# A change to a kernel

A Trainium2 kernel in raw Bass. Each change is traced through the code before it is run; then its result is given, and at the end why.

## The inputs

From the reference program:

~~~python
D_MODEL = 2048
BATCH = 1
SEQ = 256
DEPTH = 1
HEAD_DIM = 128
N_HEADS_TOTAL = D_MODEL // HEAD_DIM
N_HEADS_A = N_HEADS_TOTAL // 2
N_HEADS_B = N_HEADS_TOTAL - N_HEADS_A
DIFF_QK_DIM = HEAD_DIM // 2
WIDTH_A = N_HEADS_A * HEAD_DIM
WIDTH_B = N_HEADS_B * HEAD_DIM
MIX_WIDTH = WIDTH_A + WIDTH_B
IN_PROJ_WIDTH = 3 * WIDTH_A + 3 * WIDTH_B
DILATED_PATTERNS = ((128, 1), (512, 4), (2048, 16))
D_FF = -(-8 * D_MODEL // (3 * 256)) * 256
ROPE_THETA = 10000.0
RMS_EPS = 1e-6
Q_BLOCK = 128
MLSTM_HEADS = 8
MLSTM_QK_DIM = 128
MLSTM_V_DIM = 256
MLSTM_QK_WIDTH = MLSTM_HEADS * MLSTM_QK_DIM
MLSTM_V_WIDTH = MLSTM_HEADS * MLSTM_V_DIM
CHUNK = 64
CONV_WIDTH = D_MODEL
CONV_GROUPS = 16
CONV_K = 3
EPS = 1e-6
SPLIT_WIDTHS = (
    MLSTM_QK_WIDTH, MLSTM_QK_WIDTH,
    MLSTM_V_WIDTH, MLSTM_V_WIDTH, MLSTM_V_WIDTH,
    MLSTM_HEADS, MLSTM_HEADS,
    CONV_WIDTH, CONV_WIDTH, CONV_WIDTH, CONV_WIDTH,
    D_MODEL, D_MODEL,
)
IN_WIDTH = sum(SPLIT_WIDTHS)
def setup_inputs(seed=0):
    out = dict(first_inputs(seed))
    for name, value in second_inputs(seed + 1).items():
        if name != "x":
            out[name + "_2"] = value
    return out
def setup_inputs(seed=0):
    import zlib
    import numpy as np
    out = dict(_drawn_inputs(seed))
    spreads = {}
    factors = {'g_pre_attn': 3.55,
     'g_out_a': 4.558,
     'lambda_q1': 4.378,
     'lambda_k1': 8.0,
     'lambda_q2': 200.0,
     'g_subln_b': 6.363,
     'g_post_attn': 3.449,
     'g_pre_ffn': 2.77,
     'g_post_ffn': 3.972,
     'norm1_w_2': 6.491,
     'b_ada_2': 5.319,
     'headnorm_w_2': 200.0,
     'lambda_k2': 3.005}
    for name, (base, spread) in spreads.items():
        noise = np.random.default_rng([zlib.crc32(name.encode()), seed]).standard_normal(out[name].shape)
        drawn = base * np.exp(spread * noise) if base else spread * noise
        out[name] = __import__('jax').numpy.asarray(drawn.astype(out[name].dtype))
    for name, factor in factors.items():
        out[name] = (out[name] * factor).astype(out[name].dtype)
    return out
~~~

## The kernel

This version passes the check below. Parts that the changes do not touch are left out, as marked.

~~~python
import math
from collections import namedtuple
from contextlib import ExitStack
import numpy as np
import concourse.bass as bass
from concourse import mybir
F32 = mybir.dt.float32
F32R = mybir.dt.float32r
I32 = mybir.dt.int32
ALU = mybir.AluOpType
ACT = mybir.ActivationFunctionType
AX = mybir.AxisListType
RADD = bass.bass_isa.ReduceOp.add
P = 128
D = 2048
S = 256
NT = S // P
NK = D // P
HD = 128
# ... lines 20 to 33 left out
RAWS = 4
# ... lines 35 to 38 left out
MOD_AT = (48, 96)
# ... lines 40 to 53 left out
EARLY = 4
DIRECT = (0, 1, 2, 3)
DIRECT_PAIRS = 6
# ... lines 57 to 60 left out
def first_half(h):
    if h < 8 * EARLY:
        n, g = divmod(h, EARLY)
    else:
        g, n = divmod(h, 8)
    return g, n, n == 0, n == 7
def first_bank(g):
    return 2 * g if g < EARLY else 2 * (g % 2)
def is_direct(h):
    if h >= 8 * EARLY:
        return False
    g, n, *_ = first_half(h)
    return g in DIRECT and n < DIRECT_PAIRS
# ... lines 74 to 78 left out
def qk_turn_at(h, off):
    for i, at in enumerate(QK_TURN_AT):
        if h - off in at:
            return i, at.index(h - off)
    return None
def v_at(h):
    g, r = divmod(h - EVAC, 8)
    return V_GROUPS.index(g) if r == 0 and g in V_GROUPS else None
def unit_at(h, off):
    n, r = divmod(h - UNITS_AT - off, 4)
# ... lines 89 to 97 left out
def source_of(g):
    if g < CONV:
        return "w_in_2", 512 * g
    if g < O_AT:
        j, t = divmod(g - CONV, 4)
# ... lines 103 to 112 left out
def left_at(h):
    g, n = divmod(h - EVAC, 8)
    return g if n == 0 and 0 <= g < GROUPS_2 else None
def head_at(h, off):
    n, r = divmod(h - 44 - off, 12)
    return n if r == 0 and 0 <= n < MH else None
def conv_at(h, off):
    j, r = divmod(h - off - (8 * (CONV + 3) + EVAC), 32)
    return 4 * j + r // 2 if 0 <= j < 4 and r % 2 == 0 and r < 8 else None
def conv_turn_at(h):
    j, r = divmod(h - 1 - (8 * (CONV + 3) + EVAC), 32)
    return (j, r) if 0 <= j < 4 and r < 16 else None
SPLIT = (1, 2)
TURNS = [[(n, (u,)) for u in range(NT) for n in range(first)] + [(n, (0, 1)) for n in range(first, 8)] for first in SPLIT]
# ... lines 127 to 135 left out
def quarter_at(h, first, off):
    n, r = divmod(h - off - 8 * first, 8)
    return n if r == 0 and 0 <= n < 4 else None
class Section:
    def __init__(self, plan, name, body, n_iter, groups=0):
        self.name, self.body, self.n_iter, self.groups = name, body, n_iter, groups
        self.leads_direct = name in ("ffn", "second")
        self.n_chunks = len(body)
        self.n_halves = 2 * sum(kind == "W" for kind, *_ in body)
        self.n_ada = sum(kind == "A" for kind, *_ in body)
        assert self.n_chunks % RAWS == 0 and self.n_halves % HLS == 0
        self.chunk0, self.half0, self.ada0, self.group0 = plan.chunks, plan.halves, plan.ada, plan.groups
        self.items, half, ada = [], 0, 0
        slot_gain = [0] * RAWS
        for j, (kind, *what) in enumerate(body):
            slot = j % RAWS
            slot_gain[slot] += 16
            self.items.append(dict(kind=kind, what=what, slot=slot, j=j, half=half, ada=ada,
                                   landed=slot_gain[slot]))
            if kind == "W":
                half += 2
            else:
                ada += 1
        self.slot_gain = slot_gain
        self.landed0 = list(plan.landed)
        self.before = list(plan.last)
        n = n_iter
        plan.chunks += n * self.n_chunks
        plan.halves += n * self.n_halves
        plan.ada += n * self.n_ada
        plan.groups += n * groups
        for s in range(RAWS):
            plan.landed[s] += n * slot_gain[s]
        plan.last = [self.freed(self.items[j], n - 1) for j in range(self.n_chunks - RAWS, self.n_chunks)]
    def freed(self, it, i):
# ... lines 171 to 177 stand in the diff
    def ada_chunk(self, i, off=0):
        return self.ada0 + i * self.n_ada + off
    def group(self, i, off=0):
        return self.group0 + i * self.groups + off
    def landed(self, i, it):
        return self.landed0[it["slot"]] + i * self.slot_gain[it["slot"]] + it["landed"]
    def slot_free(self, i, it):
        j = it["j"] - RAWS
        if j >= 0:
            return self.freed(self.items[j], i)
        if isinstance(i, int) and i == 0:
            return self.before[it["j"]]
        return self.freed(self.items[self.n_chunks + j], i - 1)
class Plan:
    def __init__(self):
        self.chunks = self.halves = self.ada = self.groups = 0
        self.landed = [0] * RAWS
        self.last = [None] * RAWS
def first_body():
    body = [("A",)] * 4
    for n in range(8):
        ahead = [("A",)] * (2 if n < 7 else 0)
        if n == 0:
            body += [("W", 0)] + ahead + [("W", 1)] + ahead
            continue
        if n == 6:
            body += ahead + [("W", 2 * n), ("W", 2 * n + 1)] + ahead
            continue
        body += ahead + [("W", 2 * n)] + ahead + [("W", 2 * n + 1)]
    for c in range(16, 64):
        body.append(("W", c))
        body += [("A",)] * ADA_BEHIND.count(c)
    return body
def ffn_body():
    body = []
    for c in range(11 * NK // 2):
        body.append(("W", c // 8, 2 * (c % 8)))
        if 5 * c // 11 != 5 * (c + 1) // 11 or c in (1, 3, 40, 42):
            body.append(("A",))
    return body
def down_body():
    body = []
    for k in range(NKF):
        body.append(("W", k))
        if k < 36 and k % 3:
            body.append(("A",))
    return body
def make_plan():
# ... lines 226 to 229 left out
    add("first", first_body(), 1)
    add("ffn", ffn_body(), 1)
    add("down", down_body(), 1)
    add("second", [("W", g, k) for g in range(GROUPS_2) for k in range(0, NK, 4)], 1, groups=GROUPS_2)
    assert plan.ada == ADA_CHUNKS
    return secs
def turned_at(h):
    g, part = divmod(h - 22, 16)
    return (g, part) if 0 <= g < 11 else None
def build(nc, x, c_rows, pos_cols, smalls, lambda_q1, lambda_k1, lambda_q2, lambda_k2,
# ... lines 240 to 243 left out
    with ctx:
# ... lines 245 to 250 left out
        RAW = sb("RAW", [P, RAWS, 2048])
        HI = sb("HI", [P, HLS, 1024], F32R)
# ... lines 253 to 255 left out
        X = sb("X", [P, NT, D])
# ... lines 257 to 268 left out
        READ = sb("READ", [P, 8 * EARLY])
# ... lines 270 to 274 left out
        mod_dram = nc.dram_tensor("mod_rows", [1, len(GATE_AT) * D], F32, kind="Internal").ap()
# ... lines 276 to 285 left out
        SQG = SMALL[:, 48:56].rearrange("p (u g) -> p u g", u=NT)
        B_IF = SMALL[0:2 * MH, 176:177]
        GATE_COL = SMALL[:, 184:216]
        def region(at, *shape):
            n = int(np.prod(shape))
            assert at + n <= RF, (at, shape)
            v = R[:, at:at + n]
            if len(shape) == 2:
                return v.rearrange("p (a b) -> p a b", a=shape[0])
            if len(shape) == 3:
                return v.rearrange("p (a b c) -> p a b c", a=shape[0], b=shape[1])
            return v
        XN = region(0, NT, D)
        HT = region(4096, 4, 2 * S)
        JUNK = region(6144, 2048)
        C_ROW_2 = region(13312, 2048)
        ANG = region(16640, NT, 96)
        ANK = region(16832, NT, 96)
        LAMV = region(17120, 4, 64)
        LAMJ = region(17376, 64)
# ... lines 306 to 312 stand in the diff
        MTB = region(8192, NH, S)
        GGA = region(10240, 2048)
        QKY = [region(12288 + 1024 * n, NT, 512) for n in range(2)]
        ROT = region(14336, 2, 512)
        JUNKW = region(14336, 2, 512)
        PX = region(15360, 4, 256)
        PU = [[region(15360 + 768 * b + 384 * m, 384) for m in range(2)] for b in range(2)]
        PT = region(16384, 8, 384)
        MASKA = region(19456, 384)
        MASKB = region(19840, 384)
        COS = region(20224, NT, 96)
        SIN = region(20416, NT, 96)
        OCB = region(20608, 2, HD)
        ONES_SQUARE = region(20608, P)
        C_IN = region(13312, 2048)[0:1, :]
        OCA = [region(14336 + 256 * n, NT, HD) for n in range(4)]
        GG = region(17024, 2048)
        YG = region(0, NT, D)
        FT = region(0, NKF, S)
        FG = region(11264, 2, 1024)
# ... lines 333 to 358 left out
        names = """small_in c_in x_in x_in_1 ms_0 root_0 rstd_0 xn_0 mixc_ready c_silu c_spread cact_ready attn_in pos_in mask_in cs_done angles_done lam_ready
            ada_step gate_ready gate_out c_2_in mod_ready first_rows hi_ready lo_ready half_used group_out
# ... lines 361 to 368 left out
            ha_ready hat_ready gates_sig merged merge_t mt_ready rows_2 sq_2 x_normf normf_in out_ready last_ready out_done""".split()
        landed = [sem(f"landed{i}") for i in range(RAWS)]
        bias_in = [sem(f"bias_in{i}") for i in range(4)]
        s = namedtuple("Semaphores", names)(*[sem(n) for n in names])
        def wait(eng, which, value):
            if isinstance(value, int) and value <= 0:
                return
            eng.wait_ge(which, value)
        def chain(eng, which):
            count = [0]
            def link(ins):
                count[0] += 1
                ins.then_inc(which, 1)
                eng.wait_ge(which, count[0])
            return link
        FIRST_W = [it for it in secs["first"].items if it["kind"] == "W"]
        BIAS4 = BIAS[:].rearrange("p a b -> p (a b)").rearrange("p (a b) -> p a b", a=4)
        def turned_to(t, n, us):
            if t == 1 and us == (0,):
                return PS[:, 2 + n, 0:256].rearrange("p (k t) -> p k t", t=P)
# ... lines 389 to 401 stand in the diff
            return secs["second"].group(0, g) + 1
        def stationary(g, n):
            if g == PROJ_A:
                return QK2[:, n % 2, 512 * (n // 2):512 * (n // 2) + 512].rearrange("p (k t) -> p k t", t=S)
            return YT[:, 2 * n:2 * n + 2, :]
        block = ctx.enter_context(nc.Block())
        @block.sync
        def _(sp):
            def load(sec, it, chunk):
                sp.dma_start(RAW[:, it["slot"], :], chunk).then_inc(landed[it["slot"]], 16)
            def ada_dma(sec, it):
                load(sec, it, w_mod[ADA_ORDER[sec.ada_chunk(0, it["ada"])]])
# ... lines 414 to 420 stand in the diff
                slot_wait(sec, it)
                if it["kind"] == "A":
                    ada_dma(sec, it)
                    if it["j"] == 0:
                        for u in range(NT):
                            sp.dma_start(X[:, u, :], x[0, u * P:(u + 1) * P, :]).then_inc((s.x_in, s.x_in_1)[u], 16)
                    continue
                load(sec, it, w_first[it["what"][0]])
            sec = secs["ffn"]
            for it in sec.items:
                slot_wait(sec, it)
                if it["kind"] == "A":
                    ada_dma(sec, it)
                    continue
                load(sec, it, w_ffn[it["half"] // 2])
            sec = secs["down"]
            for it in sec.items:
                slot_wait(sec, it)
                if it["kind"] == "A":
                    ada_dma(sec, it)
                    continue
                load(sec, it, w_down[it["what"][0]])
            sp.wait_ge(s.ada_step, ADA_OF_C)
            sec = secs["second"]
            for it in sec.items:
                g, k = it["what"]
                _, at = source_of(g)
                if k == 0 and g < PROJ_B:
                    if g >= 4:
                        sp.wait_ge(s.group_out, left(g - 4))
                    sp.dma_start(BIAS4[:, g % 4, :], b_in_2[0:1, at:at + 512].to_broadcast([P, 512]))\
# ... lines 452 to 454 left out
            for n, (u, cols) in enumerate(((0, slice(0, 1024)), (0, slice(1024, 2048)), (1, slice(0, 512)), (1, slice(512, 1280)))):
                sp.wait_ge(s.out_ready, n + 1)
                sp.dma_start(out[0, u * P:(u + 1) * P, cols], X[:, u, cols]).then_inc(s.out_done, 16)
            sp.wait_ge(s.out_done, 80)
        @block.gpsimd
        def _(pool):
            def gate_rows(n, rows):
                v = mod_dram[:, n * D:(n + 1) * D]
# ... lines 463 to 465 left out
                pool.dma_start(rows, v.to_broadcast([P, D])).then_inc(s.gg_in, 16)
            pool.wait_ge(s.half_used, 26)
# ... lines 468 to 474 left out
            pool.dma_start(C_ROW_2, c_rows[1:2, :].to_broadcast([P, D])).then_inc(s.c_2_in, 16)
            gate_rows(1, GG)
            pool.wait_ge(s.post_done, 8)
            pool.dma_start(MASKM, k_mask_m).then_inc(s.m_in, 16)
            pool.dma_start(WIF, w_gates.rearrange("p (k n) -> p k n", k=NK)).then_inc(s.m_in, 16)
            pool.dma_start(B_IF, b_gates).then_inc(s.m_in, 16)
            pool.wait_ge(s.if_ready, 1)
            pool.dma_start(ROWF, ROWG[MH:2 * MH, :]).then_inc(s.f_rows, 16)
            pool.wait_ge(s.sum_m, 1)
            pool.dma_start(max_dram, ROWM).then_inc(s.max_out, 16)
            pool.wait_ge(s.max_out, 16)
            for n in range(MH):
                pool.dma_start(MAXB[:, n, :], max_dram[n:n + 1, :].to_broadcast([P, S])).then_inc(s.max_in, 16)
            pool.wait_ge(s.hat_ready, 4)
            gate_rows(2, GG2)
            pool.dma_start(NORMF, normf_w_2[None, :].to_broadcast([P, D])).then_inc(s.normf_in, 16)
        @block.scalar
        def _(act):
            link = chain(act, s.act_chain)
            def hi_half(sec, i, it, hf):
                h = sec.half(i, it["half"] + hf)
                if hf == 0:
# ... lines 497 to 504 stand in the diff
            def group_evac(g):
                q, sec = g % 2, secs["ffn"]
                act.wait_ge(s.half_used, sec.half(0, 16 * (g + 1)))
                wait(act, s.f_t, g - 1)
                act.activation(FG[:, q, :].rearrange("p (u n) -> p u n", u=NT),
                               PS[:, 4 * q:4 * q + 4:2, :], ACT.Silu).then_inc(s.f_silu, 1)
            def down_halves():
                sec = secs["down"]
                for it in sec.items:
                    if it["kind"] != "W":
                        continue
                    k = it["what"][0]
                    act.wait_ge(s.half_used, secs["ffn"].half(0, 160 + k + 1) if k < 4 else sec.half(0, it["half"]) - 6)
                    act.wait_ge(s.f_t, k // 4 + 1)
                    act.activation(XH[:, k % 4, :], FT[:, k, :], ACT.Copy).then_inc(s.xs_hi, 1)
                    for hf in range(2):
                        if k == 1 and hf == 1:
                            group_evac(10)
                        hi_half(sec, 0, it, hf)
# ... lines 524 to 539 left out
            def modulate_rows(t, n, us):
# ... lines 541 to 544 left out
                if n >= 4:
                    act.wait_ge(s.x_ready, PARTS_BEFORE + turn_no(t, n - 4, 1))
                    act.wait_ge(s.half_used, secs[("ffn", "second")[t]].half(0, 2))
                for kk in range(2):
                    k = 2 * n + kk
                    m = act.activation(modulated(n, us)[:, kk, :], turned_to(t, n, us)[:, kk, :], ACT.Identity,
                                       bias=MOD[:, MOD_AT[t] + k:MOD_AT[t] + k + 1], scale=SCALE[:, k:k + 1])
                m.then_inc(s.pair_out, 1)
            def turned_high(t, n, us):
                act.wait_ge(s.pair_out, turn_no(t, n, us[0]))
                act.activation(XH[:, 2 * n:2 * n + 2, positions_of(us)], modulated(n, us), ACT.Copy).then_inc(s.xh_ready, 1)
# ... lines 556 to 558 left out
            def first_hi(sec, h):
                later = [it for it in sec.items if it["kind"] == "W"]
# ... lines 561 to 569 left out
            for n in range(2):
                act.wait_ge(s.c_spread, n + 1)
                m = act.activation(C_ROW[:, 1024 * n:1024 * n + 1024], PS[:, 2 * n:2 * n + 2, :].rearrange("p b n -> p (b n)"), ACT.Copy)
# ... lines 573 to 582 left out
            act.activation(XN[:, 1, :], X[:, 1, :], ACT.Copy, scale=RSTD[:, 1:2]).then_inc(s.rows_normed, 1)
            for b in range(4):
                act.wait_ge(s.src_t, b + 1)
                act.activation(XT[:, 4 * b:4 * b + 4, :], PS[:, 2 * b:2 * b + 2, :].rearrange("p b (k t) -> p (b k) t", t=S),
                               ACT.Copy).then_inc(s.xt_out, 1)
# ... lines 588 to 594 left out
            sec = secs["first"]
            def x_pair(n):
# ... lines 597 to 601 left out
                act.activation(XH[:, 2 * n:2 * n + 2, :], XT[:, 2 * n:2 * n + 2, :], ACT.Copy).then_inc(s.xh_ready, 1)
            def v_evac(i):
                g = V_GROUPS[i]
                act.wait_ge(s.half_used, 8 * g + 8)
                at = 1024 * (i < 2) + 512 * (i % 2)
                act.activation(VO[:, :, at:at + 512], PS[:, first_bank(g):first_bank(g) + 2, :], ACT.Copy).then_inc(s.v_out, 1)
            def qk_evac(i, t):
                act.wait_ge(s.qk_t, 2 * i + t + 1)
                scale = 1.0 if i % 2 else -float(QKD if i < 4 else HD) ** -0.5
                act.activation(QT[i][:, 2 * t:2 * t + 2, :], PS[:, qk_turn_bank(i, t), :].rearrange("p (k t) -> p k t", t=S), ACT.Copy,
# ... lines 612 to 618 left out
            def unit_pt(n):
                act.wait_ge(s.pt_t, n + 1)
                wait(act, s.pv_done, n - 1)
                act.activation(PT[:, 6 + n % 2, :], PS[:, 6, 0:384], ACT.Copy).then_inc(s.pt_ready, 1)
            def unit_out(n):
                act.wait_ge(s.pv_done, n + 1)
                act.wait_ge(s.r_ready, n + 1)
                at = 1024 + n * HD
                for u in range(NT):
                    m = act.activation(VO[:, u, at:at + HD], PS[:, 7, u * HD:u * HD + HD], ACT.Copy, scale=RB(n, 0)[:, u:u + 1])
# ... lines 629 to 640 left out
            def dilated_pt(i):
                act.wait_ge(s.pt_t, NH + i + 1)
                act.wait_ge(s.pv_done, NH)
                act.activation(PT[:, i, :], PS[:, 6, 0:384], ACT.Copy).then_inc(s.pt_ready, 1)
            def dilated_out(i):
                act.wait_ge(s.pv_done, NH + i + 1)
                act.wait_ge(s.r_ready, NH + i + 1)
                for u in range(NT):
                    m = act.activation(VO[:, u, i * HD:i * HD + HD], PS[:, 7, u * HD:u * HD + HD], ACT.Copy, scale=RA0(i)[:, u:u + 1])
# ... lines 650 to 660 left out
            def head_norm(n, slots):
                act.wait_ge(s.mix_rstd, n + 1)
                for slot in slots:
                    at = slot * HD
                    for u in range(NT):
                        v = VO[:, u, at:at + HD]
                        m = act.activation(v, v, ACT.Copy, scale=HROOT[:, 16 * u + slot:16 * u + slot + 1])
                m.then_inc(s.mix_ready, 1)
            def mtb_evac(t):
                act.wait_ge(s.mix_t, t + 1)
                act.activation(MTB[:, 2 * t:2 * t + 2, :], PS[:, 4, :].rearrange("p (k t) -> p k t", t=S), ACT.Copy,
                               scale=MIXC[:, 1:2]).then_inc(s.mtb_ready, 1)
            def mixb_hi(t):
                act.wait_ge(s.half_used, 88 + 4 + t + 1)
                act.wait_ge(s.mtb_ready, t + 1)
                act.activation(XH[:, 8 + 2 * t:10 + 2 * t, :], MTB[:, 2 * t:2 * t + 2, :], ACT.Copy).then_inc(s.xh_ready, 1)
            def mixa_hi(b):
                act.wait_ge(s.half_used, 88 + 2 * b + 2)
                act.wait_ge(s.mix_t, 5 + b)
                act.activation(XH[:, 4 * b:4 * b + 4, :], PS[:, 4:6, :].rearrange("p b (k t) -> p (b k) t", t=S), ACT.Copy,
                               scale=MIXC[:, 0:1]).then_inc(s.xh_ready, 1)
            def part_evac():
                act.wait_ge(s.half_used, 100)
                act.activation(PART, PS[:, 0:2, :], ACT.Copy).then_inc(s.part_out, 1)
            def out_squares(n, g, src, used, us=range(NT)):
                if g == 0:
                    act.wait_ge(s.y0_ready, 1)
                wait(act, s.wo_sq, 2 * n)
                for u in us:
                    if g == 3 and u == 0:
                        act.wait_ge(s.first_rows, 1)
                    else:
                        act.wait_ge(s.half_used, used)
# ... lines 694 to 742 left out
            for h in range(sec.n_halves + 4):
                if 96 <= h < 100:
                    mixb_hi(h - 96)
                if h == 0:
                    hi_half(sec, 0, FIRST_W[0], 0)
                    hi_half(sec, 0, FIRST_W[0], 1)
                if h < 8 * EARLY and h % EARLY == 0:
                    x_pair(h // EARLY)
                if 2 <= h < sec.n_halves:
                    hi_half(sec, 0, FIRST_W[h // 2], h % 2)
# ... lines 753 to 757 left out
            def to_ffn():
                sec = secs["ffn"]
# ... lines 760 to 778 left out
            def to_second():
                sec, end = secs["second"], secs["down"].half(1, 0)
# ... lines 781 to 789 left out
                act.wait_ge(s.half_used, end)
# ... lines 791 to 811 left out
            sec = secs["ffn"]
            for it in sec.items:
                if it["kind"] != "W":
                    continue
                g = it["what"][0]
                for hf in range(2):
                    h = it["half"] + hf
                    if h in (7, 9, 11, 13, 15):
                        modulate(0, (h - 1) // 2, (0, 1))
                    if h >= 4:
                        hi_half(sec, 0, it, hf)
                    at = h % 16
                    if g and at == 3:
# ... lines 825 to 830 left out
            sec = secs["second"]
# ... lines 832 to 842 left out
            def conv_last_tap(k):
                act.wait_ge(s.conv_t, k // 4 + 1)
                wait(act, s.conv_ready, k - 1)
                act.activation(CONV_Y[:, k % 2, :], UCT[:, k % 4, :], ACT.Copy, scale=COL[:, 80 + k:81 + k]).then_inc(s.conv_y, 1)
# ... lines 847 to 865 left out
            def gate_sigmoid(g):
                act.wait_ge(s.group_out, left(g))
                at = 2048 + 512 * (g - GATE_B) if g < GATE_A else 512 * (g - GATE_A)
                v = GAB[:, :, at:at + 512]
                act.activation(v, v, ACT.Sigmoid).then_inc(s.gates_sig, 1)
            def last_merged_out():
                act.wait_ge(s.merge_t, 1)
                act.activation(YT[:, 12:16, :], PS[:, 4:6, :].rearrange("p b (k t) -> p (b k) t", t=S),
                               ACT.Copy).then_inc(s.mt_ready, 1)
            def row_squares(i, us=range(NT)):
                for u in us:
                    act.wait_ge(s.rows_2, i + 1 + u * (i == 3))
                    wait(act, s.sq_2, 2 * i + u)
                    act.activation(JUNK2, X[:, u, 512 * i:512 * i + 512], ACT.Square, accum_out=SQ2[:, u, i:i + 1])\
                       .then_inc(s.sq_2, 1)
            def split_pair_hi(g, n):
                act.wait_ge(s.half_used, sec.half(0, 8 * (g - 1) + n + 1))
                if g == PROJ_B:
                    act.wait_ge(s.conv_ready, 2 * n + 2)
                elif g == PROJ_A:
                    act.wait_ge(s.hat_ready, n // 2 + 1)
                    for k in (2 * n, 2 * n + 1):
                        m = act.activation(XH[:, k, :], HAT(k), ACT.Copy, scale=COL2[:, k:k + 1])
# ... lines 889 to 892 left out
                act.activation(XH[:, 2 * n:2 * n + 2, :], stationary(g, n), ACT.Copy).then_inc(s.xh_ready, 1)
            def beside(h):
                if h == 4:
                    act.wait_ge(s.m_in, 48)
                    act.activation(WIFH[:], WIF, ACT.Copy).then_inc(s.wif_hi, 1)
# ... lines 898 to 922 left out
            for h in range(HALVES_2 + EVAC):
                g, n = divmod(h, 8)
# ... lines 925 to 939 left out
            act.activation(v, v, ACT.Copy, scale=RSTD[:, 1:2]).then_inc(s.last_ready, 1)
# ... lines 941 to 943 left out
        def _(pe):
            def products(ready, slot, slot_k, bank_of, first, last, rows=range(NT)):
                pe.wait_ge(s.hi_ready, ready)
                for u in rows:
                    xh, xl = (v[:, slot_k, u * P:(u + 1) * P] for v in (XH, XL))
                    for x in (xh, xl):
                        for cc in range(2):
                            pe.matmul(PS[:, bank_of(u, cc), :], x, by_turns(HI[:, slot, cc * 512:(cc + 1) * 512]),
                                      start=first and x is xh, stop=False)
                pe.wait_ge(s.lo_ready, ready)
                for u in rows:
                    for cc in range(2):
                        m = pe.matmul(PS[:, bank_of(u, cc), :], XH[:, slot_k, u * P:(u + 1) * P],
                                      by_turns(LO[:, slot, cc * 512:(cc + 1) * 512]), start=False, stop=last)
                return m
            def narrow_high(sec, h, n, bank, start, us):
                pe.wait_ge(s.hi_ready, sec.half(0, h) + 1)
                for kk in range(2):
                    hi = by_turns(HI[:, h % HLS, kk * 512:(kk + 1) * 512])
                    for u in us:
                        rows = slice(u * P, (u + 1) * P)
                        pe.matmul(PS[:, bank + u, :], XH[:, 2 * n + kk, rows], hi, start=start and kk == 0, stop=False)
                        pe.matmul(PS[:, bank + u, :], XL[:, 2 * n + kk, rows], hi, start=False, stop=False)
            def narrow_low(sec, h, n, bank, stop, us):
                pe.wait_ge(s.lo_ready, sec.half(0, h) + 1)
                for kk in range(2):
                    lo = by_turns(LO[:, h % HLS, kk * 512:(kk + 1) * 512])
                    for u in us:
                        m = pe.matmul(PS[:, bank + u, :], XH[:, 2 * n + kk, u * P:(u + 1) * P], lo, start=False,
                                      stop=stop and kk == 1)
                if 1 in us:
                    m.then_inc(s.half_used, 1)
                return m
            def narrow(sec, h, n, bank, start, stop, us=range(NT)):
# ... lines 978 to 988 stand in the diff
                sec = secs["down"]
                bank = lambda hf: lambda u, cc: 4 * u + 2 * hf + cc
                for k in range(2):
                    pe.wait_ge(s.xs_lo, k + 1)
                    for hf in range(2):
                        products(sec.half(0, 2 * k + hf) + 1, 2 * k + hf, k, bank(hf), k == 0, False, (1,))
                pe.wait_ge(s.f_ready, 11)
                for k in range(2):
                    for hf in range(2):
                        products(sec.half(0, 2 * k + hf) + 1, 2 * k + hf, k, bank(hf), k == 0, False, (0,)).then_inc(s.half_used, 1)
                for it in sec.items:
                    if it["kind"] != "W" or it["what"][0] < 2:
                        continue
                    k = it["what"][0]
                    pe.wait_ge(s.xs_lo, k + 1)
                    if k == NKF - 2:
                        pe.wait_ge(s.xs_lo, NKF)
                        for u in range(NT):
                            for n in range(4):
                                h = it["half"] + n
                                m = products(sec.half(0, h) + 1, h % HLS, (k + n // 2) % 4, bank(n % 2), False, n >= 2, (u,))
                                if u == 1:
                                    m.then_inc(s.half_used, 1)
# ... lines 1012 to 1014 left out
                    for hf in range(2):
                        h = it["half"] + hf
                        products(sec.half(0, h) + 1, h % HLS, k % 4, bank(hf), False, False).then_inc(s.half_used, 1)
            def turn(u, k):
                at = (k % 2) * S + u * P
                return pe.transpose(PS[:, k // 2, at:at + P], XN[:, u, k * P:(k + 1) * P], IDENT[:])
            def turn_pair(t, n, us, rows):
# ... lines 1022 to 1024 left out
                for kk in range(2):
                    for i, u in enumerate(us):
                        m = pe.transpose(turned_to(t, n, us)[:, kk, i * P:(i + 1) * P], XN[:, u, (2 * n + kk) * P:(2 * n + kk + 1) * P],
# ... lines 1028 to 1057 left out
            def bank_7_free():
                wait(pe, s.o_done, used[0])
            sec = secs["first"]
            def qk_turn(i, t):
# ... lines 1062 to 1064 left out
                wait(pe, s.qt_ready, 2 * i + t if i < 4 else 0)
                for kk in range(2):
                    for u in range(NT):
                        cols = slice((2 * t + kk) * P, (2 * t + kk + 1) * P)
                        m = pe.transpose(PS[:, qk_turn_bank(i, t), kk * S + u * P:kk * S + (u + 1) * P], QKY[i % 2][:, u, cols], IDENT[:])
                m.then_inc(s.qk_t, 1)
            def unit_score(n):
# ... lines 1072 to 1074 left out
                wait(pe, s.neg_ready, n)
# ... lines 1076 to 1081 left out
            def unit_turn(n):
                pe.wait_ge(s.attn_ready, n + 1)
                pe.wait_ge(s.qt_ready, 8)
                wait(pe, s.pt_ready, n)
# ... lines 1086 to 1088 left out
            def unit_pv(n):
                at = 1024 + n * HD
# ... lines 1091 to 1094 left out
                for u in range(NT):
                    for kk in range(u + 1):
                        m = pe.matmul(PS[:, 7, u * HD:(u + 1) * HD], PT[:, 6 + n % 2, (u + kk) * P:(u + kk + 1) * P],
                                      VO[:, kk, at:at + HD], start=kk == 0, stop=kk == u, skip_group_check=True)
# ... lines 1099 to 1108 left out
            def dilated_turn(i):
                pe.wait_ge(s.exp_done, 32 + 2 * i + 2)
                pe.wait_ge(s.pt_ready, NH + i)
                for u in range(NT):
                    for kk in range(u + 1):
                        m = pe.transpose(PS[:, 6, (u + kk) * P:(u + kk + 1) * P], PX[:, 2 * i % 4 + u, kk * P:(kk + 1) * P], IDENT[:])
                m.then_inc(s.pt_t, 1)
            def dilated_pv(i):
                at = i * HD
# ... lines 1118 to 1121 left out
                for u in range(NT):
                    for kk in range(u + 1):
                        m = pe.matmul(PS[:, 7, u * HD:(u + 1) * HD], PT[:, i, (u + kk) * P:(u + kk + 1) * P], VO[:, kk, at:at + HD],
                                      start=kk == 0, stop=kk == u, skip_group_check=True)
                m.then_inc(s.pv_done, 1)
            def mixb_turn(t):
                pe.wait_ge(s.mix_ready, t + 1)
                pe.wait_ge(s.neg_ready, NH)
                wait(pe, s.mtb_ready, t)
                for kk in range(2):
                    at = 1024 + (2 * t + kk) * HD
                    for u in range(NT):
                        m = pe.transpose(PS[:, 4, kk * S + u * P:kk * S + (u + 1) * P], VO[:, u, at:at + HD], IDENT[:])
                m.then_inc(s.mix_t, 1)
            def mixa_turn(b):
# ... lines 1137 to 1141 left out
                for kk in range(4):
                    for u in range(NT):
                        m = pe.transpose(PS[:, 4 + kk // 2, kk % 2 * S + u * P:kk % 2 * S + (u + 1) * P],
                                         VO[:, u, (4 * b + kk) * HD:(4 * b + kk + 1) * HD], IDENT[:])
# ... lines 1146 to 1167 left out
            for h in range(sec.n_halves):
                if h < 96:
                    g, n, start, stop = first_half(h)
                    bank = first_bank(g)
                    if start and g >= EARLY:
                        before = g - 4 if g < 6 else g - 2
                        if before in QK_GROUPS:
                            pe.wait_ge(s.qk_out, QK_GROUPS.index(before) + 1)
                            if before in QK_GROUPS[4:]:
                                pe.wait_ge(s.qt_ready, 2 * QK_GROUPS.index(before) + 2)
                        else:
                            pe.wait_ge(s.v_out, V_GROUPS.index(before) + 1)
                    if start and g == 5:
                        pe.wait_ge(s.qt_ready, 6)
                    if g == 0:
                        pe.wait_ge(s.xh_ready if n < DIRECT_PAIRS else s.x_ready, n + 1)
                    if h == 8 * EARLY:
# ... lines 1185 to 1206 left out
                if is_direct(h):
# ... lines 1208 to 1211 left out
            sec = secs["ffn"]
            def first_half_of_ffn(h, u):
                it = sec.items[0]
                pe.wait_ge(landed[it["slot"]], sec.landed(0, it))
                pe.wait_ge(s.pair_out, turn_no(0, 0, u))
                for cc in range(2):
                    m = pe.matmul(PS[:, 2 * u + cc, :], modulated(0, (u,))[:, h, :],
                                  RAW[:, it["slot"], 1024 * h + 512 * cc:1024 * h + 512 * cc + 512], start=h == 0, stop=False)
                if u == 1:
                    m.then_inc(s.half_used, 1)
# ... lines 1222 to 1232 left out
            sec = secs["ffn"]
            for it in sec.items:
                if it["kind"] != "W":
# ... lines 1236 to 1238 left out
                for hf in range(2):
                    h = it["half"] + hf
                    if h < 2:
                        continue
                    if k + hf == 0:
                        wait(pe, s.f_ready, g - 1)
                    if h < 16 and h % 2 == 0:
                        pe.wait_ge(s.x_ready, PARTS_BEFORE + turn_no(0, h // 2, 1))
                    products(sec.half(0, h) + 1, h % HLS, k + hf, lambda u, cc: 4 * q + 2 * u + cc, k + hf == 0, k + hf == NK - 1)\
                        .then_inc(s.half_used, 1)
# ... lines 1249 to 1252 left out
            sec = secs["second"]
# ... lines 1254 to 1267 left out
            def m_score(n):
                pe.wait_ge(s.mq_ready, n + 1)
                wait(pe, s.pm_ready, n)
# ... lines 1271 to 1273 left out
            def m_pv(n):
                pe.wait_ge(s.group_out, left(V_AT + n // 2))
                pe.wait_ge(s.pm_ready, n + 1)
                wait(pe, s.mo_done, n)
# ... lines 1278 to 1282 left out
            def last_merged_turn():
                for kk in range(4):
                    for u in range(NT):
                        at = S * (kk % 2) + u * P
                        m = pe.transpose(PS[:, 4 + kk // 2, at:at + P], GAB[:, u, (12 + kk) * P:(13 + kk) * P], IDENT[:])
# ... lines 1288 to 1310 left out
            def first_half_of_second(h, u):
                it = sec.items[0]
                pe.wait_ge(landed[it["slot"]], sec.landed(0, it))
                pe.wait_ge(s.pair_out, turn_no(1, h, u))
                for kk in range(2):
                    m = pe.matmul(PS[:, bank_of(0) + u, :], modulated(h, (u,))[:, kk, :],
                                  RAW[:, it["slot"], 1024 * h + 512 * kk:1024 * h + 512 * kk + 512], start=h + kk == 0, stop=False)
                if u == 1:
                    m.then_inc(s.half_used, 1)
# ... lines 1320 to 1328 left out
            turn_pair(1, 3, (0, 1), 9)
            for h in range(2, HALVES_2):
                g, n = divmod(h, 8)
                if h < 8:
                    pe.wait_ge(s.x_ready, PARTS_BEFORE + turn_no(1, h, 1))
                if n == 0 and g >= 2:
                    pe.wait_ge(s.group_out, left(g - 2))
                if g in SWITCHES:
                    pe.wait_ge(s.x_ready, PARTS_SWITCH + 8 * SWITCHES[g] + n + 1)
                if h == HALVES_2 - 4:
                    for i in range(4):
                        m = narrow(sec, h + i, n + i, bank_of(g), False, i == 3, (0,))
                    m.then_inc(s.first_rows, 1)
                narrow(sec, h, n, bank_of(g), n == 0, n == 7, (1,) if h >= HALVES_2 - 4 else range(NT))
                beside(h)
        @block.vector
        def _(dve):
            link = chain(dve, s.dve_chain)
            def split_half(sec, i, it, hf):
                h = sec.half(i, it["half"] + hf)
# ... lines 1349 to 1356 stand in the diff
            def ada_chunk(sec, it):
                a = ADA_ORDER[sec.ada_chunk(0, it["ada"])]
                w = RAW[:, it["slot"], :]
                dve.wait_ge(landed[it["slot"]], sec.landed(0, it))
                if a == ADA_OF_C:
                    dve.wait_ge(s.cact_ready, 2)
                dve.tensor_tensor_reduce(w, w, C_ROW if a < ADA_OF_C else C_ROW_2, 1.0, 0.0, ALU.mult, ALU.add,
                                         MOD[:, a:a + 1]).then_inc(s.ada_step, 1)
                for n, at in enumerate(GATE_AT):
                    if a == at + NK - 1:
                        gate(n)
                if a == MOD_AT[0] + 31:
                    modulation(2, 1, 14, 16, ADA_WITH_FFN + 4)
                if a == MOD_AT[1] + 31:
                    modulation(3, 2, 0, 16, MOD_AT[1] + 32)
            def gate(n):
                v = MOD[:, GATE_AT[n]:GATE_AT[n] + NK]
                dve.wait_ge(s.ada_step, GATE_AT[n] + NK)
                col = GATE_COL[:, 0:NK]
                wait(dve, s.gate_out, 16 * n)
# ... lines 1377 to 1401 left out
            def down_low():
                sec = secs["down"]
                for it in sec.items:
                    if it["kind"] == "A":
# ... lines 1406 to 1410 left out
                    for hf in range(2):
                        if k == 1 and hf == 1:
                            gated(10)
                        split_half(sec, 0, it, hf)
                        if (part := turned_at(secs["ffn"].n_halves + it["half"] + hf)) is not None:
                            f_turn(*part)
            def mean_square(u, parts):
                link(dve.tensor_reduce(SQ[:, u:u + 1], parts, AX.X, ALU.add))
                dve.tensor_scalar(MEANSQ[:, u:u + 1], SQ[:, u:u + 1], 1.0 / D, EPS, ALU.mult, ALU.add).then_inc(s.ms_ready, 1)
# ... lines 1420 to 1434 left out
            def modulation(no, n, first, last, done):
                at = MOD_AT[n - 1]
                shift, scale = slice(at + first, at + last), slice(at + 16 + first, at + 16 + last)
                dve.wait_ge(s.ada_step, done)
                link(dve.tensor_tensor(MOD[:, shift], MOD[:, shift], BCOL[:, shift], ALU.add))
                link(dve.tensor_tensor(MOD[:, scale], MOD[:, scale], BCOL[:, scale], ALU.add))
                dve.scalar_tensor_tensor(out=SCALE[:, first:last], in0=MOD[:, scale], scalar=1.0,
                                         in1=COL[:, 16 * n + first:16 * n + last], op0=ALU.add, op1=ALU.mult).then_inc(s.mod_ready, 1)
# ... lines 1443 to 1448 left out
            def first_split(sec, h):
                later = [it for it in sec.items if it["kind"] == "W"]
                split_half(sec, 0, later[h // 2], h % 2)
            def to_ffn():
# ... lines 1453 to 1469 left out
                first_split(secs["ffn"], 2)
# ... lines 1471 to 1479 left out
                first_split(secs["ffn"], 3)
                normed_rows(range(NT), slice(1024, 2048))
                turned_low(0, 2, (0, 1))
            def to_second():
# ... lines 1484 to 1519 left out
                first_split(secs["second"], 2)
# ... lines 1521 to 1524 left out
                first_split(secs["second"], 3)
# ... lines 1526 to 1531 left out
            sec = secs["first"]
# ... lines 1533 to 1536 left out
            def first_rstd_0():
                dve.wait_ge(s.sq_done, 1)
                dve.tensor_scalar(MEANSQ[:, 0:1], SQ[:, 0:1], 1.0 / D, EPS, ALU.mult, ALU.add).then_inc(s.ms_0, 1)
# ... lines 1540 to 1543 left out
            def first_rstd_1():
                dve.wait_ge(s.sq_done, 2)
                dve.tensor_scalar(MEANSQ[:, 1:2], SQ[:, 1:2], 1.0 / D, EPS, ALU.mult, ALU.add).then_inc(s.ms_ready, 1)
# ... lines 1547 to 1576 left out
            def first_scale(n):
                v = MOD[:, 4 * n:4 * n + 4]
                dve.wait_ge(s.ada_step, 4 * n + 4)
# ... lines 1580 to 1598 left out
            def rope(i):
# ... lines 1600 to 1604 left out
                dve.wait_ge(s.half_used, 29 + g if g < EARLY else 8 * g + 8)
                if i >= 2:
                    dve.wait_ge(s.qk_t, 2 * i - 2)
                wait(dve, s.qk_ready, i)
# ... lines 1609 to 1625 left out
            def unit_max(n):
# ... lines 1627 to 1629 left out
                wait(dve, s.pt_t, n - 1)
# ... lines 1631 to 1635 left out
            def unit_combine(n):
                dve.wait_ge(s.exp_done, 4 * n + 4)
                wait(dve, s.o_done, n - 1)
# ... lines 1639 to 1643 left out
                first, second = PU[n % 2]
                for u in range(NT):
                    cols = slice(P * u, P * u + P * (u + 1))
                    m = dve.scalar_tensor_tensor(out=first[:, cols], in0=second[:, cols], scalar=RB(n, 1)[:, u:u + 1], in1=first[:, cols],
                                                 op0=ALU.mult, op1=ALU.add)
                m.then_inc(s.attn_ready, 1)
            def unit_clamp(n):
                dve.wait_ge(s.o_done, n + 1)
                wait(dve, s.ssq_done, 2 * n)
# ... lines 1653 to 1694 left out
            def out_first_group():
                dve.wait_ge(s.half_used, 120)
                dve.wait_ge(s.part_out, 1)
                dve.tensor_tensor(VO[:, :, 0:512], PS[:, 2:4, :], PART, ALU.add).then_inc(s.y0_ready, 1)
            def beside_first(h):
# ... lines 1700 to 1703 left out
                if h in ROPE_AT:
                    rope(ROPE_AT.index(h))
# ... lines 1706 to 1745 left out
            for it in sec.items:
                if it["kind"] == "A":
# ... lines 1748 to 1760 left out
                for hf in range(2):
                    h = it["half"] + hf
                    if h < EARLY * DIRECT_PAIRS and h % EARLY == 0 and h:
                        x_low(h // EARLY - 1)
                    if h == EARLY * DIRECT_PAIRS:
                        x_low(DIRECT_PAIRS - 1)
                    if EARLY * DIRECT_PAIRS <= h < 8 * EARLY and h % EARLY == 0:
                        x_low(h // EARLY)
                    if 96 <= h < 100:
                        mixb_low(h - 96)
                    split_half(sec, 0, it, hf)
# ... lines 1772 to 1775 left out
            sec = secs["ffn"]
            for it in sec.items:
                if it["kind"] == "A":
# ... lines 1779 to 1781 left out
                for hf in range(2):
                    h = it["half"] + hf
                    if h in (7, 9, 11, 13, 15):
                        turned_low(0, (h - 1) // 2, (0, 1))
                    if h >= 4:
                        split_half(sec, 0, it, hf)
# ... lines 1788 to 1793 left out
            sec = secs["second"]
# ... lines 1795 to 1817 left out
            def m_mask(n):
# ... lines 1819 to 1821 left out
                wait(dve, s.pm_ready, n)
                dve.tensor_tensor(WX[:, 0:256], MAXB[:, n, :], MASKM[:, 0:256], ALU.add)
                dve.tensor_tensor(WX[:, 256:384], MAXB[:, n, 128:256], MASKM[:, 256:384], ALU.add).then_inc(s.w_x, 1)
            def m_probs(n):
                dve.wait_ge(s.w_e, 2 * n + 2)
                dve.wait_ge(s.ms_done, n + 1)
                wait(dve, s.mpv_done, n)
# ... lines 1829 to 1839 left out
            def m_turn(n, part):
                if part == 0:
                    if n == 0:
                        dve.wait_ge(s.group_out, left(V_AT - 1))
                    wait(dve, s.ms_done, n)
# ... lines 1845 to 1849 left out
            def conv_turn(j, part):
# ... lines 1851 to 1855 left out
                at = 2 * (part % 8)
                m = turn(lambda a, b: rows[q32(a), :, :, q32(b)], lambda b, a: columns[q32(b), :, :, q32(a)], BLOCKS[at:at + 2])
# ... lines 1858 to 1908 left out
            def leave(g):
                y = PS[:, bank_of(g):bank_of(g) + 2, :]
                dve.wait_ge(s.half_used, sec.half(0, 8 * g + 8))
# ... lines 1912 to 1936 left out
                if CONV <= g < O_AT:
                    j, t = divmod(g - CONV, 4)
# ... lines 1939 to 1952 left out
                elif g < Z_AT:
                    dst = OT[:, g % 2]
                    wait(dve, s.mssq, 4 * (g - O_AT - 1))
# ... lines 1956 to 2021 left out
            for h in range(HALVES_2 + EVAC):
                g, n = divmod(h, 8)
# ... lines 2024 to 2030 left out
            def last_rows(u):
                g, cols = GROUPS_2 - 1, slice(1536, 2048)
                v = X[:, u, cols]
                if u:
                    dve.wait_ge(s.half_used, sec.half(0, HALVES_2))
# ... lines 2036 to 2062 left out
def laid_out(inputs):
# ... lines 2064 to 2069 left out
    turned = [w[name].T.reshape(-1, P, D) for name in ("w_ada", "w_ada_2")]
# ... lines 2071 to 2079 left out
    def first():
        for n in range(16):
            halves = []
            for h in (2 * n, 2 * n + 1):
                g, k, *_ = first_half(h)
                piece = rows(w_in_group(g), 2 * k, 2)
                halves.append(piece if is_direct(h) else even_first(piece))
# ... lines 2087 to 2092 left out
    def ffn():
# ... lines 2094 to 2096 left out
    def second():
        for g in range(GROUPS_2):
            name, at = source_of(g)
            for k in range(0, NK, 4):
                yield [(even_first if g + k else np.asarray)(rows(w[name][:, at:at + 512], k, 4))]
# ... lines 2102 to 2104 left out
    return {"w_mod": in_turn(*turned), "w_first": chunks(first()), "w_ffn": chunks(ffn()),
            "w_down": even_first(w["w_down"].reshape(NKF, P, 2048)), "w_second": chunks(second()),
            "w_gates": rows(w["w_in_2"][:, GATES_AT:GATES_AT + 16], 0, NK).reshape(P, 16 * NK),
            "b_gates": np.asarray(inputs["b_in_2"])[0, GATES_AT:GATES_AT + 16].reshape(16, 1),
            "c_rows": np.concatenate([np.asarray(inputs[n]).reshape(1, D) for n in ("c", "c_2")]), "pos_cols": np.asarray(inputs["positions"]).reshape(NT, P).T,
# ... lines 2110 to 2128 left out
def kernel(**inputs):
# ... lines 2130 to 2137 left out
    args["out"] = nc.dram_tensor("out_dram", (1, S, D), F32, kind="ExternalOutput").ap()
# ... lines 2139 to 2141 left out
~~~

## The check

Each version is built for the chip and then run in the instruction-level simulator with its race detector on. The run must end, and the outputs must be finite and agree with the reference within bounds. A version can fail by a data race, a semaphore race, a deadlock, NaN or inf, wrong values, a read of memory that it has not written, or a refusal by the build. The simulator fills memory that was never written with NaN and refuses most reads of bytes that still belong to an earlier tile. The race detector takes semaphore waits and drains, with what follows from them, as order. Queue order serves between TensorE's matmuls and transposes, except in the row-tile case below; on another engine it does not order a compute instruction's write after an earlier compute instruction's read, whatever the distance. It also counts as data races, when nothing orders them, two engines on one PSUM bank and 32-partition quadrant, reads included; two matmuls from different row tiles of one tiling mode into one bank and quadrant; and two Pool instructions in which different Q7 cores both read or both write the same 16 partitions, the cores being counted from each operand's start partition. A wait on an engine's compute instruction covers its earlier compute instructions. Most reads of SBUF or PSUM bytes last written under another tensor's name are refused, padding included.

## Change 1, to the kernel above

~~~diff
--- before.py
+++ after.py
@@ -171,7 +171,7 @@
         if it["kind"] == "W" and self.leads_direct and it["half"] == 0:
             return "P", self.half(i, 2)
         if it["kind"] == "W":
-            return "D" if self.half0 == 0 and is_direct(it["half"]) else "W", self.half(i, it["half"]) + 2
+            return "P" if self.half0 == 0 and is_direct(it["half"]) else "W", self.half(i, it["half"]) + 2
         return "A", self.ada_chunk(i, it["ada"]) + 1
     def half(self, i, off):
         return self.half0 + i * self.n_halves + off
@@ -306,7 +306,6 @@
         VO = region(0, NT, 2048)
         XT = region(4096, NK, S)
         JUNKX = region(8192, 2048)
-        WHOLE = region(8192, 4, 1024)
         JUNKD = region(8192, 1024)
         QT = [region(at + 1024 * n, 4, S) for at in (8192, 4096) for n in range(4)]
         PART = region(4096, NT, 512)
@@ -389,13 +388,11 @@
             return PS[:, 4 + n % 4, :].rearrange("p (k t) -> p k t", t=S)[:, :, positions_of(us)]
         def modulated(n, us):
             return HT[:, n % 4, :].rearrange("p (k t) -> p k t", t=S)[:, :, positions_of(us)]
-        def as_it_is(h):
-            n, g = divmod(h, EARLY)
-            return WHOLE[:, (n * len(DIRECT) + DIRECT.index(g)) % 4, :]
         def by_turns(v):
             return v.rearrange("p (a b) -> p b a", a=2)
         def steps(sec, it, hf):
-            return 3 if sec.leads_direct and it["half"] + hf == 2 else 1
+            direct = {"first": EARLY * DIRECT_PAIRS, "ffn": 2, "second": 2}.get(sec.name)
+            return direct + 1 if it["half"] + hf == direct else 1
         def bank_of(g):
             return 2 * (g % 2)
         def left(g):
@@ -414,7 +411,7 @@
             def slot_wait(sec, it):
                 freed = sec.slot_free(0, it)
                 if freed is not None:
-                    sp.wait_ge({"W": s.lo_ready, "D": s.hi_ready, "A": s.ada_step, "P": s.half_used}[freed[0]], freed[1])
+                    sp.wait_ge({"W": s.lo_ready, "A": s.ada_step, "P": s.half_used}[freed[0]], freed[1])
             sp.dma_start(C_IN, c_rows[0:1, :]).then_inc(s.c_in, 16)
             sec = secs["first"]
             for it in sec.items:
@@ -497,8 +494,6 @@
                     act.wait_ge(landed[it["slot"]], sec.landed(i, it))
                 whole = RAW[:, it["slot"], hf * 1024:(hf + 1) * 1024]
                 if is_direct(h):
-                    wait(act, s.half_used, h + 1 - 4 * EARLY // len(DIRECT))
-                    act.activation(as_it_is(h), whole, ACT.Copy).then_inc(s.hi_ready, 1)
                     return
                 wait(act, s.half_used, h + 1 - HLS)
                 act.activation(HI[:, (it["half"] + hf) % HLS, :], whole, ACT.Copy).then_inc(s.hi_ready, steps(sec, it, hf))
@@ -978,11 +973,13 @@
                 narrow_high(sec, h, n, bank, start, us)
                 return narrow_low(sec, h, n, bank, stop, us)
             def narrow_direct(sec, h, n, bank, start, stop):
-                pe.wait_ge(s.hi_ready, sec.half(0, h) + 1)
+                it = FIRST_W[h // 2]
+                pe.wait_ge(landed[it["slot"]], sec.landed(0, it))
                 for kk in range(2):
+                    at = 1024 * (h % 2) + 512 * kk
                     for u in range(NT):
                         m = pe.matmul(PS[:, bank + u, :], XT[:, 2 * n + kk, u * P:(u + 1) * P],
-                                      as_it_is(h)[:, kk * 512:(kk + 1) * 512], start=start and kk == 0,
+                                      RAW[:, it["slot"], at:at + 512], start=start and kk == 0,
                                       stop=stop and kk == 1)
                 m.then_inc(s.half_used, 1)
             def down_products():
@@ -1349,8 +1346,6 @@
                 if is_direct(h):
                     return
                 dve.wait_ge(s.hi_ready, h + 1)
-                if h and is_direct(h - 1):
-                    dve.memset(READ[:, 0:1], 0.0).then_inc(s.lo_ready, h)
                 slot = (it["half"] + hf) % HLS
                 dve.tensor_tensor(LO[:, slot, :], RAW[:, it["slot"], hf * 1024:(hf + 1) * 1024],
                                   HI[:, slot, :].bitcast(F32), ALU.subtract).then_inc(s.lo_ready, steps(sec, it, hf))
~~~

### Trace

1. The diff, in order.
 - `freed`: direct chunks of section "first" change from `"D"` (`hi_ready`) to `"P"` (`half_used`), value `half + 2`.
 - `WHOLE`, the staging view at 8192 of `R`, goes.
 - `as_it_is` goes; `steps` now gives 25 at half 24 of "first", 3 at half 2 of "ffn" and "second", else 1.
 - `slot_wait` loses the `"D"` key.
 - `hi_half`: a direct half loses its `half_used` wait, its copy and its `hi_ready` increment. The `landed` wait stays.
 - `narrow_direct`: waits on `landed`, and reads `RAW` instead of `WHOLE`.
 - `split_half`: the `READ` memset that raised `lo_ready` by `h` goes.

2. Which halves are direct? `is_direct` needs h < 32, `divmod(h, 4)` giving g in 0..3, and n < 6. So h = 0..23, chunks W0..W11. Chunk W12 (halves 24, 25) is not direct; no chunk is mixed.

3. `freed`. For W0, "P" with 2; for W5, 12; for W11 (half 22), 24. `narrow_direct` ends with `m.then_inc(s.half_used, 1)`, and the loop goes through h in order from 0, so `half_used` is h + 1 after half h. Value `half + 2` therefore means that both halves of the chunk have been multiplied. The Trainium skill's TensorE page states that matmuls start and complete in program order, so the last matmul's increment covers the earlier ones. The first branch (`leads_direct`, half 0) is only for "ffn" and "second". `self.half0 == 0` keeps later sections out.

4. The dictionary without "D". Can any item still return "D"? That literal stood only in `freed`, and `before` is filled through `plan.last` from `freed`. The keys W, A and P remain, so no lookup fails.

5. `hi_ready` count. Before, 24 direct copies gave 24 and half 24 gave 25. Now halves 0..23 give 0, and half 24 gives `steps` = 24 + 1 = 25. `narrow_high` waits `sec.half(0, 24) + 1` = 25; half 25 gives 26. From there the totals are as before. In "ffn", halves 0 and 1 skip the copy and half 2 adds 3, the old number; "second" is alike. For "down", `.get` gives None, `it["half"] + hf == None` is false, and the result is 1; `direct + 1` is never evaluated.

6. `lo_ready` count. Before, the memset added 24 and the subtract 1. Now the subtract at half 24 adds 25. `narrow_low` waits 25, and the slot wait of W12 waits 26, which half 25 brings. Only the Vector engine raises this semaphore in the printed lines. Could a waiter need a number from 1 to 24? The printed direct path asked for those from `hi_ready` in `narrow_direct`, and that wait is replaced. Waiters in left-out lines cannot be read.

7. The new read. `RAW[:, it["slot"], at:at + 512]` with `it = FIRST_W[h // 2]`, `at = 1024 * (h % 2) + 512 * kk`. For h = 0: W0, columns 0..511 and 512..1023. For h = 13: W6, 1024..2047. For h = 23: W11, 1024..2047. The old copy took `hf * 1024` onward and was cut at `kk * 512`: the same bytes. The host uses `piece if is_direct(h) else even_first(piece)`, so a plain column order is right here and `by_turns` is not needed. Both operands are fp32 in SBUF, as in `first_half_of_ffn`, and the output is 512 fp32, one bank.

8. Who writes those bytes? `load` writes `RAW` slot by DMA and raises `landed[slot]` by 16. PE waits for `sec.landed(0, it)`: W0 is j = 4, slot 0, second load of that slot, so 32. Slot 0 first held A chunk j = 0, freed through `ada_step` 1. The wait sits in every direct half, so both halves are covered.

9. Who overwrites them? The load j + 4 waits for "P". For W0 that is j = 8, an A chunk, waiting `half_used` 2; its in-place product on the Vector engine waits its own `landed`. Does any other engine still read a direct chunk? ACT's copy is gone, and `split_half` returns. PE is the sole reader and PE's count guards it.

10. ACT's leftover wait. `if hf == 0: act.wait_ge(landed[...])` still runs, with no signal afterwards. W1 (j = 7, slot 3) may be consumed by PE and slot 3 reloaded at j = 11 before ACT reaches that wait. Can a partial sum from j = 11 satisfy it early? Load j = 11 is issued only after `half_used` 4, which follows PE's own full `landed` wait. So load 7 has delivered all 16 before load 11 begins; the two are never in flight together, which is the hazard the Trainium skill's DMA page describes. The wait is a "greater or equal" on a growing count, met by one fixed ordered sequence. It does not hang and guards no later read.

11. Deadlock. Slots now wait for PE, which waits `xh_ready` n + 1 at g = 0. `x_pair(n)` runs on ACT at h = 4n, and `first_scale(n)` needs `ada_step` 4n + 4. The body starts with 4 A, then W0 A A W1 A A, so 8 A by j = 9; W2 is at j = 12 after 10. Pair 1 needs 8, pair 2 needs 12 and has 14 before W4, pair 5 needs 24 and has 26 before W10. Each needed A chunk precedes its W in the load order.

12. ACT's side of the same cycle. Before `x_pair(n)` ACT passes `hi_half(4n - 1)`, so W(2n - 1) must land. Its slot hangs at worst on an earlier W, at most W(2n - 2), which needs only pair n - 1, already issued on ACT. For n = 0, W0 lands with A slots alone. No printed line closes a ring. The exact place of `first_scale` on the Vector queue is left out.

13. The removed ACT wait. `half_used >= h - 3` guarded reuse of the four `WHOLE` buffers, which no longer exist. At half 24, `wait(act, s.half_used, 25 - HLS)` stands before the first use of a `HI` slot in this section, where no direct half has touched `HI`. `LO` follows through `hi_ready`. Stationary data: `XT` is still guarded by `xh_ready`; its later overwriters keep their own printed waits, such as `half_used` in `v_evac` and `rope`.

14. The memset's neighbours. `READ` stays allocated and nothing printed reads it. The Vector queue loses one write that ordered nothing else, because the next instruction waits `hi_ready` 25 itself.

15. Weighing. Counts, layout and slot release all agree. The riskiest new access is PE's read of `RAW` against the reload; `return "P" ..., self.half(i, it["half"]) + 2` with the in-order `half_used` closes it. The residual doubts are ACT's idle `landed` wait and unseen users of the removed names. The forecast is a pass.

Verdict before the run: it passes the check (chance of passing: 82 in 100).

### Result

The version passed the check.

## Why change 1 passed

A near version failed with a data race:

~~~text
RaceCondition: Single-core race (core 0)
READ(HI) without proper synchronization with prior op WRITE(HI) which is Activation instruction #610, but this READ is only synchronized with Activation instructions through #609.
Prior Instruction I-2638 : ACT Activation wait:S[half_used]>=326 out=[dt.float32r@HI_set+1024:[[4096, 128], [1, 1024]]] in=[dt.float32@RAW_set+1024:[[8192, 128], [1, 1024]], 0, 1, 0] func=ActivationFunctionType.Copy  update:S[hi_ready]++1
[cut]
~~~

From that version to this one:

~~~diff
--- before.py
+++ after.py
@@ -392,5 +392,5 @@
             return v.rearrange("p (a b) -> p b a", a=2)
         def steps(sec, it, hf):
-            direct = 2 if sec.leads_direct else EARLY * DIRECT_PAIRS
+            direct = {"first": EARLY * DIRECT_PAIRS, "ffn": 2, "second": 2}.get(sec.name)
             return direct + 1 if it["half"] + hf == direct else 1
         def bank_of(g):
~~~

The easiest place to break was the semaphore step. Direct halves no longer raise `hi_ready`, and the memset that raised `lo_ready` by 24 is gone, so half 24 of "first" must add 25 at once. In no other section may such a jump happen at half 24. The line that keeps this is `{"first": EARLY * DIRECT_PAIRS, "ffn": 2, "second": 2}.get(sec.name)`: "down" gets None and every step there is 1.

The near version's `else EARLY * DIRECT_PAIRS` also caught "down". That section begins at half 128 + 176 = 304, so its half 24 is 328 and would raise `hi_ready` from 328 to 353. The message's write waits `half_used` 326 and writes `HI_set+1024`. This fits half 329 in slot 1 with an `HLS` of 4; its line is left out, but the message's row step of 4096 in `HI`, which is `HLS` times 1024, gives the value. A reader of half 329 waits only for 330, already met by 353, so it is ordered through #609 and not #610. The reader is likely PE's `products` or the Vector subtract; the message does not name it.

The new `RAW` read is held by `landed` before it and by `"P"` with `half + 2` against the reload. These rules come from the code and the message.

On a chip. No chip run of this version is shown, and a pass in the simulator leaves that open.

The trace in hindsight. The forecast was right. Step 5 decided it: it took "down" separately and found a step of 1, exactly where the near version failed. Steps 3, 8 and 9 rightly closed the `RAW` read.

Step 13 is false in "its later overwriters keep their own printed waits, such as `half_used` in `v_evac`": `v_evac` writes `VO`, words 0 to 4095, while `XT` is 4096 to 8191. The writes of `rope`, the step's other example, are left out. Printed overwriters of those words include `qk_evac` for i of 4 and above, `part_evac`, which waits `half_used` 100, and later `modulate_rows`, which writes `HT` from word 4096.

Steps 6, 12 and 14 rested partly on left-out lines: other `lo_ready` waiters, the place of `first_scale`, users of `READ`. The pass settles these for the simulator.

To carry over. When instructions that raised a shared counter are removed and one later increment makes up the total, evaluate that increment's condition in every section that uses the helper, since a jump in the wrong section lets later waits pass early.
